# A change to a kernel

A Trainium2 kernel in raw Bass. Each change is traced through the code before it is run; then its result is given, and at the end why.

## The inputs

From the reference program:

~~~python
D_MODEL = 1024
BATCH = 1
SEQ = 1024
DEPTH = 1
HEAD_DIM = 64
N_ATTN_HEADS = 12
ATTN_WIDTH = N_ATTN_HEADS * HEAD_DIM
CONV_CHANNELS = D_MODEL // 4
MIX_WIDTH = ATTN_WIDTH + CONV_CHANNELS
IN_WIDTH = 3 * ATTN_WIDTH + 2 * CONV_CHANNELS
CONV_WIDTH = 31
DILATED_BRANCHES = ((128, 1), (512, 4), (2048, 16))
ATTN_BLOCK = 128
ROPE_THETA = 500000.0
ROPE_DIM = HEAD_DIM // 4
N_EXPERTS = 32
TOP_K = 4
D_FF = D_MODEL
SWIGLU_LIMIT = 7.0
SWIGLU_ALPHA = 1.702
MOE_BLOCK = 128
PLE_DIM = 256
NORM_EPS = 1e-6
kernel_name = "hymba_dilated_conformer_moe_ple_layer"
_drawn_inputs = setup_inputs
def setup_inputs(seed: int = 0) -> dict:
    key = jax.random.key(seed)
    ks = jax.random.split(key, 24)
    f32 = jnp.float32
    nrm = lambda k, shape, scale: jax.random.normal(k, shape, f32) * scale
    gain = lambda k, shape: 1.0 + 0.05 * jax.random.normal(k, shape, f32)
    x = jax.random.normal(ks[0], (BATCH, SEQ, D_MODEL), f32)
    p = jax.random.normal(ks[1], (DEPTH, BATCH, SEQ, PLE_DIM), f32)
    offsets = jax.random.randint(ks[2], (BATCH, 1), 0, 4096, dtype=jnp.int32)
    positions = offsets + jnp.arange(SEQ, dtype=jnp.int32)[None, :]
    return {
        "x": x,
        "p": p,
        "positions": positions,
        "g_mix_pre": gain(ks[3], (DEPTH, D_MODEL)),
        "w_in": nrm(ks[4], (DEPTH, D_MODEL, IN_WIDTH), D_MODEL ** -0.5),
        "w_dw": nrm(ks[5], (DEPTH, CONV_WIDTH, 1, CONV_CHANNELS), CONV_WIDTH ** -0.5),
        "b_dw": nrm(ks[6], (DEPTH, CONV_CHANNELS), 0.01),
        "g_conv_ln": gain(ks[7], (DEPTH, CONV_CHANNELS)),
        "b_conv_ln": nrm(ks[8], (DEPTH, CONV_CHANNELS), 0.01),
        "w_out": nrm(ks[9], (DEPTH, MIX_WIDTH, D_MODEL), MIX_WIDTH ** -0.5),
        "g_mix_post": gain(ks[10], (DEPTH, D_MODEL)),
        "g_ffn_pre": gain(ks[11], (DEPTH, D_MODEL)),
        "w_router": nrm(ks[12], (DEPTH, D_MODEL, N_EXPERTS), D_MODEL ** -0.5),
        "b_router": nrm(ks[13], (DEPTH, N_EXPERTS), 0.01),
        "w_gate_up": nrm(ks[14], (DEPTH, N_EXPERTS, D_MODEL, 2 * D_FF), D_MODEL ** -0.5),
        "b_gate_up": nrm(ks[15], (DEPTH, N_EXPERTS, 2 * D_FF), 0.01),
        "w_down": nrm(ks[16], (DEPTH, N_EXPERTS, D_FF, D_MODEL), D_FF ** -0.5),
        "b_down": nrm(ks[17], (DEPTH, N_EXPERTS, D_MODEL), 0.01),
        "g_ffn_post": gain(ks[18], (DEPTH, D_MODEL)),
        "w_ple": nrm(ks[19], (DEPTH, PLE_DIM, D_MODEL), PLE_DIM ** -0.5),
        "w_ple_gate": nrm(ks[20], (DEPTH, D_MODEL, D_MODEL), D_MODEL ** -0.5),
        "g_ple_post": gain(ks[21], (DEPTH, D_MODEL)),
    }
def setup_inputs(seed=0):
    import zlib
    import numpy as np
    out = dict(_drawn_inputs(seed))
    spreads = {}
    factors = {'b_gate_up': 8.0, 'b_down': 8.0}
    for name, (base, spread) in spreads.items():
        noise = np.random.default_rng([zlib.crc32(name.encode()), seed]).standard_normal(out[name].shape)
        drawn = base * np.exp(spread * noise) if base else spread * noise
        out[name] = __import__('jax').numpy.asarray(drawn.astype(out[name].dtype))
    for name, factor in factors.items():
        out[name] = (out[name] * factor).astype(out[name].dtype)
    return out
~~~

## The kernel

This version passes the check below. Parts that the changes do not touch are left out, as marked.

~~~python
from contextlib import ExitStack
import concourse.bass as bass
from concourse import mybir
P = 128
F32 = mybir.dt.float32
F32R = mybir.dt.float32r
I32 = mybir.dt.int32
U32 = mybir.dt.uint32
ALU = mybir.AluOpType
ACT = mybir.ActivationFunctionType
T = 1024
D = 1024
NT = T // P
KD = D // P
HEADS = 12
HD = 64
AW = HEADS * HD
PAIRS = HEADS // 2
CC = 256
TAPS = 31
TAPS_PER_PAIR = (TAPS - 1) // PAIRS
E = 32
TOPK = 4
DFF = 1024
PLE = 256
EPS = 1e-6
LIMIT = 7.0
ALPHA = 1.702
NEG = -1.0e30
BLK = 2 * P
MAX_ITEMS = E + T * TOPK // (BLK + 1)
MAX_BLOCKS = E + T * TOPK // P
PIECES = 12
RAW = 6
HI = 6
LO = 4
GROUP = 32
TWO_PI = 6.283185307179586
# ... lines 39 to 41 left out
ROUND = 1.5 * 2.0 ** 23
PI_IN = 3.1415925
class Count:
    def __init__(self, start=0):
        self.start, self.n = start, 0
    def up(self, k=1):
        self.n += k
        return self.start + self.n
def layer(nc, x, p_in, positions, g_mix_pre, w_in, w_dw, b_dw, g_conv_ln, b_conv_ln, w_out, g_mix_post,
# ... lines 51 to 53 left out
    with outer:
        stack = [outer]
        def sb(name, shape, dt=F32):
            return stack[-1].enter_context(nc.sbuf_tensor(name, shape, dt))
        def sem(name):
            return outer.enter_context(nc.semaphore(name))
        bank = outer.enter_context(nc.psum_tensor("bank", [P, 8, 512], F32))
        def banks(b, n=1):
            return bank[:, b:b + n, :].rearrange("p b c -> p (b c)")
        h1_dram = nc.dram_tensor("h1_scratch", (T, D), F32, kind="Internal").ap()
        u2_dram = nc.dram_tensor("u2_scratch", (T, D), F32, kind="Internal").ap()
        list_dram = nc.dram_tensor("token_list", (E * T, 1), I32, kind="Internal").ap()
        y_dram = nc.dram_tensor("expert_rows", (MAX_BLOCKS * P, D), F32, kind="Internal").ap()
        bias_dram = nc.dram_tensor("bias_parts", (E, 2, 3 * D), F32, kind="Internal").ap()
        tab_dram = nc.dram_tensor("item_table", (P, 8), I32, kind="Internal").ap()
        cst = sb("cst", [P, 416 + 8])
        ident = cst[:, 0:128]
# ... lines 71 to 78 left out
        small = sb("small", [P, P * 8])
        tab = small[0:1, :].bitcast(I32)
        raw = sb("raw", [P, RAW, 4, 512])
        zeros = sb("zeros", [P, 256])
# ... lines 83 to 86 left out
        mixT = xall
# ... lines 88 to 93 left out
        qraw = sb("qraw", [P, T])
        rotc = sb("rotc", [P, T])
        qsw = sb("qsw", [P, T])
        qT = [sb(f"qT{i}", [P, T]) for i in range(2)]
        kT = [sb(f"kT{i}", [P, T]) for i in range(2)]
        S = [sb(f"S{i}", [P, T]) for i in range(4)]
        PT = sb("PT", [P, 2, 2, 512])
        mlog = sb("mlog", [P, T])
        cosT = sb("cosT", [P, T])
        sinT = sb("sinT", [P, T])
        glu = sb("glu", [P, 2, TAPS - 1 + T])
        conv = sb("conv", [P, 2, T])
        o_sb = small[:, 0:2 * P].rearrange("p (i n) -> p i n", i=2)
        stat = small[:, 2 * P:2 * P + 64]
        gpre = small[:, 320:320 + KD]
        wdw = small[:, 336:336 + 2 * TAPS].rearrange("p (c k) -> p c k", c=2)
        cvec = small[:, 400:406].rearrange("p (k c) -> p k c", k=3)
        wconv = raw[:, 0:2].rearrange("p a b c -> p (a b c)").rearrange("p (k n) -> p k n", k=KD)
        V = raw[:, 0:3].rearrange("p a b c -> p (a b c)").rearrange("p (t n) -> p t n", t=NT)
        wv = xall[:, 0:PAIRS].rearrange("p a b -> p (a b)").rearrange("p (k n) -> p k n", k=KD)
        bias_all = raw[:, 3:6].rearrange("p a b c -> p (a b c)")[0:E, 0:3 * D]
        bias_top = raw[:, 3:6].rearrange("p a b c -> p (a b c)")[0:E, 3 * D:6 * D]
        stack.pop()
        mid.close()
        proj = ExitStack()
# ... lines 119 to 138 left out
        M = sb("M", [P, E])
# ... lines 140 to 206 left out
        zeros_set = sem("zeros_set")
        rows_zero = sem("rows_zero")
# ... lines 209 to 237 left out
        qk_ready = sem("qk_ready")
        v_done = sem("v_done")
        v_ready = sem("v_ready")
        s_done = sem("s_done")
        mask_done = sem("mask_done")
        negmax = sem("negmax")
        exp_done = sem("exp_done")
        pt_done = sem("pt_done")
        pt_act = sem("pt_act")
        pt_dve = sem("pt_dve")
        pv_done = sem("pv_done")
        rden_done = sem("rden_done")
        o_ready = sem("o_ready")
        ot_done = sem("ot_done")
        mix_ready = sem("mix_ready")
        ln_dve = sem("ln_dve")
        ln_pe = sem("ln_pe")
        ln_act = sem("ln_act")
        stage2_end = sem("stage2_end")
        wout_in = sem("wout_in")
        vec3_in = sem("vec3_in")
        xr_in = [sem(f"xr_in{i}") for i in range(2)]
        stage_a = sem("stage_a")
        out_done = sem("out_done")
        a3 = sem("a3")
        d3 = sem("d3")
# ... lines 264 to 323 left out
        EXPERT, ROW, TWO, NTWO, LIVE, BEFORE, START, YROW = range(8)
        ITEM_MAX = {EXPERT: E - 1, ROW: E * T - BLK, TWO: 1, NTWO: MAX_ITEMS, LIVE: 1, BEFORE: MAX_ITEMS,
                    YROW: (MAX_BLOCKS - 2) * P}
        def read(eng, n, what):
            return eng.value_load(tab[0:1, bass.ds(n * 8 + what, 1)], min_val=0, max_val=ITEM_MAX[what])
        def hold(eng, s, value):
            eng.wait_ge(s, value)
            eng.sem_inc(tick, 1)
# ... lines 332 to 334 left out
        TWO_STEP = 37
        TABLE_STEP = 43
        STEPS = PAIRS * NT
        def part(i):
            return 1 if i < 4 else 2
        def width(i, c):
            n = (i + 1) * P
            return min(n, 512) if c == 0 else n - 512
        def chunk(s, c):
            g, i = s // NT, s % NT
            return 12 * g + (i if i < 4 else 2 * i - 4) + c
        def late(s):
            return 4 * (s // NT) + max(s % NT - 4, 0)
        def proj_part(s):
            g, i = s // NT, s % NT
            if i < 6:
                pair, j = g + 1, 1 + i // 2
            else:
                pair, j = g + 2, 0
            return (pair, j) if pair < PAIRS else None
        def group(pair, j):
            return 4 * pair + j
        MEAN = {4 * NT + 6: 0, 4 * NT + 7: 1}
        VAR = {5 * NT + 1: 0, 5 * NT + 2: 1}
        SQUARES, ROOT, AFFINE, GATES, CONV_OUT = 5 * NT, 5 * NT + 3, 5 * NT + 4, 5 * NT + 5, 5 * NT + 6
        def col(v, n):
            return v.rearrange("(k p) -> p k", p=P)
        def expert_piece(sp, e, c, slot):
            dst = raw[:, slot]
            if c < 8:
                j, half = c // 2, c % 2
                rows = w_gate_up[0, bass.ds(e, 1), half * 512:half * 512 + 512, :].rearrange(
                    "e (k p) n -> p (e k) n", p=P)
                sp.dma_start(dst[:, :, 0:256], rows[:, :, j * 256:j * 256 + 256]).then_inc(raw_in[slot], 16)
                sp.dma_start(dst[:, :, 256:512],
                             rows[:, :, DFF + j * 256:DFF + j * 256 + 256]).then_inc(raw_in[slot], 16)
# ... lines 371 to 375 left out
        def raw_value(n, c):
            first = 32
            second = 32 if c % RAW < 2 else 16
            return n * (first + second) + (first if c < RAW else first + second)
        class Items:
            def __init__(self, eng, name, fields):
                self.eng, self.fields = eng, fields
                self.reg = {f: eng.alloc_register(f"{name}_item{f}") for f in fields}
                self.twos = eng.alloc_register(f"{name}_twos")
                eng.reg_mov(self.twos, 0)
                self.ahead(0)
            def ahead(self, n):
                for f in self.fields:
                    self.eng.reg_mov(self.reg[f], read(self.eng, n, f))
            def value(self, f):
                return self.eng.snap(self.reg[f], min_val=0, max_val=ITEM_MAX[f])
# ... lines 392 to 404 left out
        def gate_bank(blocks, b, q):
            return banks(2 * b + q % 2) if len(blocks) == 2 else banks(2 + q % 2)
        def down_bank(b, d):
            return banks(2 * b + d)
        def pool_fin(pool):
            def fetch5(i, s):
                t = 2 * i + s
                hold(pool, rsel_set, t + 1)
                for k in range(TOPK):
                    pool.indirect_dma_start(out=yg[s][:, k], out_offset=None, in_=y_dram,
                                            in_offset=bass.IndirectOffsetOnAxis(ap=rsel[:, s, k:k + 1], axis=0)
                                            ).then_inc(yg_in[s], 16)
            with pool.Fori(0, NT // 2) as i:
                fetch5(i, 0)
                fetch5(i, 1)
        def experts_pe(pe):
            pe.wait_ge(bias_zero, 2)
            def turn_rows(b, k, before):
                pe.wait_ge(xg_in[b], 16 * k + 16)
                if b == 1:
                    pe.wait_ge(xlo_ready[0], before)
                elif before is not None:
                    pe.wait_ge(xlo_ready[1], before)
                for j in range(KD):
                    mm = pe.transpose(banks(4, 2)[:, j * P:j * P + P], xg[:, b, j * P:j * P + P], ident)
                mm.then_inc(xt4_done[b], 1)
            def turn_hidden(b, j, k):
                pe.wait_ge(hid_ready[b], 4 * k + j + 1)
                pe.wait_ge(hlo_ready[b], 4 * k + j)
                for h in range(2):
                    mm = pe.transpose(banks(6 + b)[:, h * P:h * P + P], hid[:, b, j % 2, h * P:h * P + P], ident)
                mm.then_inc(ht_done[b], 1)
            def gate_bank_free(blocks, n, b, q, k, k1):
                if q >= 2:
                    pe.wait_ge(gu_used[b], 4 * k + q - 1)
                elif len(blocks) == 2 and b == 0:
                    pe.wait_ge(y_used[0][q], n)
                else:
                    pe.wait_ge(y_used[1][q], k1)
                    pe.wait_ge(gu_used[0], 4 * n)
            def bias_row(dst, q, b, kind):
                mm = pe.matmul(dst, one_r[:], bsp[:, q * 512:q * 512 + 512], start=True, stop=False)
                if b == 0 and q in (3, 5):
                    mm.then_inc(bias_used[kind], 1)
            def three(dst, stat_hi, stat_lo, b, kt, c, w, last):
                hi, lo = whi[:, c % HI, w], wlo[:, c % LO, w]
                pe.matmul(dst, stat_hi[:, b, kt], hi, start=False, stop=False)
                pe.matmul(dst, stat_lo[:, b, kt], hi, start=False, stop=False)
                return pe.matmul(dst, stat_hi[:, b, kt], lo, start=False, stop=last)
            def gate_piece(blocks, n, b, c, k, k1):
                q, half = c // 2, c % 2
                dst = gate_bank(blocks, b, q)
                if half == 0:
                    gate_bank_free(blocks, n, b, q, k, k1)
                    if q == 0:
                        pe.wait_ge(xlo_ready[b], k + 1)
                        pe.wait_ge(bias_in[0], 16 * n + 16)
                    bias_row(dst, q, b, 0)
                for j in range(4):
                    mm = three(dst, xhi, xlo, b, half * 4 + j, c, j, half == 1 and j == 3)
                return mm
# ... lines 466 to 543 left out
            def ffn_part(i, s):
                t = 2 * i + s
                act.wait_ge(ffn_act, 2 * t)
                act.wait_ge(ffn_dve, F5 * t + 4)
                act.activation(junk5[:], ffn[:], ACT.Square, accum_out=st5[:, s, 0:1]).then_inc(ffn_act, 1)
                act.wait_ge(ffn_dve, F5 * t + 6)
                act.activation(st5[:, s, 2:3], st5[:, s, 1:2], ACT.Sqrt).then_inc(ffn_act, 1)
            def columns5(i, s):
                act.wait_ge(t5_done, 2 * i + s + 1)
                act.activation(h2T[:].rearrange("p k n -> p (k n)"), banks(0, 2), ACT.Copy).then_inc(t5_ready, 1)
                act.activation(pT[:].rearrange("p k n -> p (k n)"), banks(2)[:, 0:2 * P], ACT.Copy).then_inc(t5_ready, 1)
            def gates5(i, s):
                t = 2 * i + s
                act.wait_ge(g5_done, t + 1)
                act.wait_ge(ple_act, 3 * t)
                act.activation(sg5[:], banks(4, 2), ACT.Sigmoid).then_inc(ple_act, 1)
            def ple_part(i, s):
                t = 2 * i + s
                act.wait_ge(ple_read, t + 1)
                act.activation(sg5[:], ple[:], ACT.Square, accum_out=st5[:, s, 3:4]).then_inc(ple_act, 1)
                act.wait_ge(ple_dve, L5 * t + 2)
                act.activation(st5[:, s, 5:6], st5[:, s, 4:5], ACT.Sqrt).then_inc(ple_act, 1)
            def two_tiles(i, s, j, r):
                ffn_part(j, r)
                gates5(i, s)
                columns5(j, r)
                ple_part(i, s)
# ... lines 571 to 581 left out
            def split_lo(n, c):
                dve.wait_ge(hi_ready, PIECES * n + c + 1)
                dve.tensor_tensor(wlo[:, c % LO], raw[:, c % RAW], whi[:, c % HI].bitcast(F32),
                                  ALU.subtract).then_inc(lo_ready, 1)
            def columns(b, k):
                dve.wait_ge(xhi_ready[b], k + 1)
                dve.tensor_tensor(xlo[:, b].rearrange("p k n -> p (k n)"), banks(4, 2),
                                  xhi[:, b].rearrange("p k n -> p (k n)").bitcast(F32),
                                  ALU.subtract).then_inc(xlo_ready[b], 1)
            def clamp(blocks, b, j, k):
                if b == 1:
                    dve.wait_ge(gu_done, 4 * k + j + 1)
                src = gate_bank(blocks, b, j)
                dve.wait_ge(hid_ready[b], 4 * k + j)
                dve.tensor_scalar(gat[:, b], src[:, 0:256], LIMIT, None, ALU.min).then_inc(gat_ready[b], 1)
                dve.tensor_scalar(upc[:, b], src[:, 256:512], LIMIT, -LIMIT, ALU.min, ALU.max).then_inc(gu_used[b], 1)
            def gated(b, j, k):
                dve.wait_ge(sig_done[b], 4 * k + j + 1)
                dve.tensor_tensor(sig[:, b], gat[:, b], sig[:, b], ALU.mult).then_inc(gs_done[b], 1)
                dve.wait_ge(gs_done[b], 4 * k + j + 1)
                if j >= 2:
                    dve.wait_ge(ht_done[b], 4 * k + j - 1)
                else:
                    dve.wait_ge(ht_done[b], 4 * k)
                dve.scalar_tensor_tensor(out=hid[:, b, j % 2], in0=upc[:, b], scalar=1.0, in1=sig[:, b],
                                         op0=ALU.add, op1=ALU.mult).then_inc(hid_ready[b], 1)
            def hidden(b, j, k):
                dve.wait_ge(hhi_ready[b], 4 * k + j + 1)
                dve.tensor_tensor(hlo[:, b, 2 * j:2 * j + 2].rearrange("p k n -> p (k n)"), banks(6 + b)[:, 0:256],
                                  hhi[:, b, 2 * j:2 * j + 2].rearrange("p k n -> p (k n)").bitcast(F32),
                                  ALU.subtract).then_inc(hlo_ready[b], 1)
# ... lines 613 to 651 left out
            def pick(i, s):
                t = 2 * i + s
                dve.tensor_copy(rsel[:, s], row_of[:, bass.ds(t, 1)].rearrange("p t k -> p (t k)")).then_inc(rsel_set, 1)
# ... lines 655 to 703 left out
            def pair5(i, following=True):
                ffn_part(i, 1)
                ple_part(i, 0)
                ffn_part(i + 1, 0, following)
                ple_part(i, 1)
# ... lines 709 to 715 left out
        def _(sp):
# ... lines 717 to 720 left out
            def load_q(g):
                sp.dma_start(wq[:], w_in[0, :, g * P:g * P + P].rearrange("(k p) n -> p k n", p=P)).then_inc(wq_in, 16)
            def load_k(g):
                sp.dma_start(wk[:], w_in[0, :, AW + g * P:AW + g * P + P].rearrange(
                    "(k p) n -> p k n", p=P)).then_inc(wk_in, 16)
            def swap(g, m):
                half = HD // 8
                sp.wait_ge(raw_ready, group(g, 2 * m + 1) + 1)
                sp.wait_ge(qk_ready, 2 * g + m) if g or m else sp.wait_ge(swap_zero, 1)
                for r in (0, HD):
                    sp.dma_start(qsw[r:r + half], qraw[r + half:r + 2 * half]).then_inc(swap_in, 16)
                    sp.dma_start(qsw[r + half:r + 2 * half], qraw[r:r + half]).then_inc(swap_in, 16)
# ... lines 733 to 760 left out
            for c in range(3, RAW):
                expert_piece(sp, 0, c, c)
            sp.wait_ge(pv_done, STEPS)
            for c in range(3):
                expert_piece(sp, 0, c, c)
            sp.wait_ge(stage2_end, 4)
            sp.dma_start(wr[:], w_router[0].rearrange("(k p) n -> p k n", p=P)).then_inc(vec3_in, 16)
            sp.dma_start(br[:], b_router[0].partition_broadcast(P)).then_inc(vec3_in, 16)
# ... lines 769 to 774 left out
            def store3(i, s):
                t = 2 * i + s
                sp.wait_ge(d3, D3 * t + 4)
                sp.dma_start(h1_dram[bass.ds(t * P, P), :], h1[s][:]).then_inc(h1_out[s], 16)
                sp.wait_ge(d3, D3 * t + 7)
                sp.dma_start(u2_dram[bass.ds(t * P, P), :], u2[s][:]).then_inc(u2_out[s], 16)
# ... lines 781 to 795 left out
            def bias_rows(e, k):
                lo, hi = (0, 2 * DFF) if k == 0 else (2 * DFF, 3 * DFF)
                sp.dma_start(bsp[0:2, lo:hi].bitcast(F32),
                             bias_dram[bass.ds(e, 1), :, lo:hi].rearrange("e t n -> (e t) n")).then_inc(bias_in[k], 16)
# ... lines 800 to 832 left out
            def load5(i, s):
                t = 2 * i + s
                sp.dma_start(h2[s][:], h1_dram[bass.ds(t * P, P), :]).then_inc(h5_in[s], 16)
                sp.dma_start(pt[s][:], p_in[0, 0, bass.ds(t * P, P), :]).then_inc(h5_in[s], 16)
            def store5(i, s):
                t = 2 * i + s
                sp.wait_ge(ple_dve, L5 * t + L5)
                sp.dma_start(out[0, bass.ds(t * P, P), :], h2[s][:]).then_inc(out_dma[s], 16)
# ... lines 841 to 852 left out
        def _(pool):
            pool.memset(zeros[:], 0.0).then_inc(zeros_set, 1)
            pool.memset(ones[:], 1.0).then_inc(ones_set, 1)
            pool.memset(glu[:, :, 0:TAPS - 1], 0.0).then_inc(glu_pad, 1)
            pool.memset(qsw[:], 0.0).then_inc(swap_zero, 1)
            pool.dma_start(gpre, col(g_mix_pre[0], KD), allow_slow_non_contiguous=True).then_inc(vec_in, 16)
            pool.dma_start(qT[0][:].bitcast(I32), positions[0].partition_broadcast(P)).then_inc(vec_in, 16)
            for k, v in enumerate((b_dw, g_conv_ln, b_conv_ln)):
                pool.dma_start(cvec[:, k], col(v[0], 2), allow_slow_non_contiguous=True).then_inc(taps_in, 16)
            for c in range(2):
                pool.dma_start(wdw[:, c], w_dw[0, :, 0, c * P:c * P + P].rearrange("k p -> p k"),
                               allow_slow_non_contiguous=True).then_inc(taps_in, 16)
            pool.wait_ge(trig_ready, 2)
            for g in range(PAIRS):
                for m in range(2):
                    pool.wait_ge(raw_ready, group(g, 2 * m + 1) + 1)
                    pool.wait_ge(qk_ready, 2 * g + m)
                    pool.tensor_tensor(rotc[:], qraw[:], cosT[:], ALU.mult).then_inc(cos_part, 1)
            pool.wait_ge(mix_ready, STEPS)
            pool.memset(o_sb[:, 0, 0:1], 0.0).then_inc(stage2_end, 1)
            pool.wait_ge(stage2_end, 4)
            pool.memset(zero_i[:], 0).then_inc(zero_set, 1)
            pool.wait_ge(list_zero, 16)
            with pool.Fori(0, NT) as t:
                hold(pool, d3, D3 * t + D3)
                for k in range(TOPK):
                    pool.indirect_dma_start(out=list_dram, out_offset=bass.IndirectOffsetOnAxis(
                        ap=row_i[:, k:k + 1], axis=0), in_=tid_i[:], in_offset=None).then_inc(ids_out, 16)
            pool.wait_ge(ids_out, 16 * TOPK * NT)
            pool.memset(zero_i[:, 0:1], 0).then_inc(stage3_end, 1)
            pool.wait_ge(stage3_end, 4)
            pool.wait_ge(tab_in, 16)
            for s in range(2):
                pool.wait_ge(u2_out[s], 16 * NT // 2)
            def fetch_rows(n, b, k):
                row = read(pool, n, ROW) + b * P
                pool.wait_ge(xt4_done[b], k)
                pool.dma_start(ids[:, b:b + 1], list_dram[bass.ds(row, P), :]).then_inc(ids_in[b], 16)
                hold(pool, ids_in[b], 16 * k + 16)
                pool.indirect_dma_start(out=xg[:, b], out_offset=None, in_=u2_dram,
                                        in_offset=bass.IndirectOffsetOnAxis(ap=ids[:, b:b + 1], axis=0)
                                        ).then_inc(xg_in[b], 16)
            def prepare(n):
                fetch_rows(n, 0, n)
                with pool.If(read(pool, n, TWO) > 0):
                    fetch_rows(n, 1, read(pool, n, NTWO))
# ... lines 899 to 909 left out
        def _(pe):
# ... lines 911 to 918 left out
            def project(w, first_bank):
                for half in range(2):
                    for k in range(KD):
                        mm = pe.matmul(banks(first_bank + half), w(k), uT[:, k, half * 512:half * 512 + 512],
                                       start=(k == 0), stop=(k == KD - 1))
                return mm
            def qk_part(pair, j, bank_no, k0, k1):
                w, half = (wq, wk)[j // 2], j % 2
                if k0 == 0:
                    pe.wait_ge((wq_in, wk_in)[j // 2], 16 * pair + 16)
                for k in range(k0, k1):
                    mm = pe.matmul(banks(bank_no), w[:, k], uT[:, k, half * 512:half * 512 + 512],
                                   start=(k == 0), stop=(k == KD - 1))
                if k1 == KD:
                    mm.then_inc(proj_done, 1)
# ... lines 934 to 952 left out
            def scores(s):
                g, i = s // NT, s % NT
                if i == 0:
                    pe.wait_ge(qk_ready, 2 * g + 2)
                for c in range(part(i)):
                    n = width(i, c)
                    if c == 0 and s > 0:
                        pe.wait_ge(mask_done, 2 * chunk(s - 1, 0) + 2)
                    elif c == 1 and (i > 4 or g > 0):
                        pe.wait_ge(mask_done, 2 * chunk(s - 1 if i > 4 else s - 5, 1) + 2)
                    for h in range(2):
                        r = slice(h * HD, h * HD + HD)
                        mm = pe.matmul(banks(2 * c + h)[:, 0:n], qT[g % 2][r, i * P:i * P + P],
                                       kT[g % 2][r, c * 512:c * 512 + n], start=True, stop=True)
                    mm.then_inc(s_done, 1)
            def turn_probs(s, c, h):
                i = s % NT
                pe.wait_ge(exp_done, 2 * s + h + 1)
                if c == 1:
                    pe.wait_ge(pt_act, 2 * s + h + 1)
                elif s > 0 and part((s - 1) % NT) == 2:
                    pe.wait_ge(pt_dve, 2 * late(s - 1) + h + 1)
                elif s > 0:
                    pe.wait_ge(pt_act, 2 * (s - 1) + h + 1)
                for k in range(width(i, c) // P):
                    mm = pe.transpose(banks(4 + h)[:, k * P:k * P + P],
                                      S[2 * (s % 2) + h][:, c * 512 + k * P:c * 512 + k * P + P], ident)
                mm.then_inc(pt_done, 1)
            def values(s):
                g, i = s // NT, s % NT
                if s >= 1:
                    pe.wait_ge(mix_ready, s)
                for h in range(2):
                    dst = banks(6)[:, i % 2 * P + h * HD:i % 2 * P + h * HD + HD]
                    pe.wait_ge(pt_act, 2 * s + h + 1)
                    for k in range(i + 1):
                        if k == 4:
                            pe.wait_ge(pt_dve, 2 * late(s) + h + 1)
                        mm = pe.matmul(dst, PT[:, k // 4, h, k % 4 * P:k % 4 * P + P],
                                       V[:, k, g * P + h * HD:g * P + h * HD + HD], start=(k == 0), stop=(k == i))
                mm.then_inc(pv_done, 1)
            def turn_out(s):
                i = s % NT
                pe.wait_ge(o_ready, s + 1)
                pe.transpose(banks(6)[:, 256 + i % 2 * P:256 + i % 2 * P + P], o_sb[:, i % 2], ident).then_inc(ot_done, 1)
            def fill(s, k0, k1):
                what = proj_part(s)
                if what is None:
                    return
                pair, j = what
                base = s % 2 * 4
                if base + k0 == 0:
                    pe.wait_ge(raw_ready, group(pair, j))
                qk_part(pair, j, 7, base + k0, base + k1)
            def conv_mean(half):
                pe.wait_ge(conv_step, 2 * TAPS)
                pe.wait_ge(raw_ready, 4 * PAIRS)
                if half == 1:
                    pe.wait_ge(ln_dve, 2)
                for c in range(2):
                    mm = pe.matmul(banks(7), ones[:], conv[:, c, half * 512:half * 512 + 512], start=(c == 0), stop=(c == 1))
                mm.then_inc(ln_pe, 1)
            def conv_var(half):
                pe.wait_ge(ln_act, 2)
                pe.wait_ge(ln_dve, 4 + half)
                for c in range(2):
                    mm = pe.matmul(banks(7), ones[:], glu[:, c, half * 512:half * 512 + 512], start=(c == 0), stop=(c == 1))
                mm.then_inc(ln_pe, 1)
            pe.wait_ge(v_ready, NT)
            scores(0)
            qk_part(1, 0, 7, 0, KD)
            for s in range(STEPS):
                i = s % NT
                if i < NT - 1:
                    scores(s + 1)
                fill(s, 0, 2)
                if s > 0:
                    turn_out(s - 1)
                for h in range(2):
                    turn_probs(s, 0, h)
                fill(s, 2, 3)
                if part(i) == 2:
                    for h in range(2):
                        turn_probs(s, 1, h)
                if part(i) == 2:
                    values(s)
                    fill(s, 3, 4)
                else:
                    fill(s, 3, 4)
                    values(s)
                if s in MEAN:
                    conv_mean(MEAN[s])
                if s in VAR:
                    conv_var(VAR[s])
                if i == NT - 1 and s + 1 < STEPS:
                    scores(s + 1)
            turn_out(STEPS - 1)
            pe.wait_ge(mix_ready, STEPS)
            pe.wait_ge(ln_dve, 13)
            pe.transpose(banks(7)[:, 0:P], ident, ident).then_inc(stage2_end, 1)
            pe.wait_ge(stage2_end, 4)
            pe.wait_ge(wout_in, 16)
            pe.wait_ge(vec3_in, 64)
            def out_proj(i, s):
                t = 2 * i + s
                pe.wait_ge(stage_a, t + 1)
                if not (isinstance(i, int) and i == 0):
                    pe.wait_ge(d3, D3 * (t - 2) + 3)
                for half in range(2):
                    for k in range(KD):
                        mm = pe.matmul(banks(2 * s + half), mixS[s][:, k], wout[:, k, half * 512:half * 512 + 512],
                                       start=(k == 0), stop=(k == KD - 1))
                mm.then_inc(out_done, 1)
# ... lines 1066 to 1090 left out
            pe.matmul(banks(1)[:, 0:1], tri, item[:, TWO:TWO + 1], start=True, stop=True).then_inc(n2_done, 1)
            pe.transpose(banks(7)[:, 0:P], ident, ident).then_inc(stage3_end, 1)
            pe.wait_ge(stage3_end, 4)
            pe.wait_ge(tab_in, 16)
# ... lines 1095 to 1097 left out
        def _(act):
            def square_x(t):
                act.wait_ge(x_in[t // 2], 32)
                if t >= 2:
                    act.wait_ge(x_stat, t - 1)
                act.activation(PT[:, t % 2].rearrange("p h n -> p (h n)"), xall[:, t], ACT.Square,
                               accum_out=stat[:, t:t + 1]).then_inc(x_stat, 1)
            def scale_x(t):
                act.wait_ge(x_var, 2 * t + 2)
                act.activation(stat[:, 8 + t:9 + t], stat[:, 16 + t:17 + t], ACT.Sqrt).then_inc(x_rstd, 1)
                if t % 2 == 0:
                    act.wait_ge(x_rstd, t + 1)
                    if t >= 4:
                        act.wait_ge(xt_done, t - 3)
                    act.activation(S[t % 4][:], xall[:, t], ACT.Copy, scale=stat[:, 8 + t:9 + t]).then_inc(xn_even, 1)
            square_x(0)
            for t in range(NT):
# ... lines 1115 to 1117 left out
            for c in range(2):
                act.wait_ge(cproj_done, c + 1)
                act.activation(PT[:, c].rearrange("p h n -> p (h n)"), banks(4 * c + 2, 2), ACT.Sigmoid).then_inc(sig_ready, 1)
            act.wait_ge(angle_step, 16)
            act.activation(sinT[:], sinT[:], ACT.Sin).then_inc(trig_ready, 1)
            act.activation(cosT[:], cosT[:], ACT.Sin).then_inc(trig_ready, 1)
            def qk_raw(pair, j, bank_no):
                act.wait_ge(proj_done, group(pair, j) + 1)
                act.wait_ge(qk_ready, 2 * pair + j // 2)
                half = j % 2
                act.activation(qraw[:, half * 512:half * 512 + 512], banks(bank_no), ACT.Copy,
                               scale=HD ** -0.5 if j < 2 else 1.0).then_inc(raw_ready, 1)
            for j in range(4):
                qk_raw(0, j, j)
            for t in range(NT):
                act.wait_ge(v_done, t + 1)
                act.activation(V[:, t], banks(4 + 2 * (t % 2), 2)[:, 0:AW], ACT.Copy).then_inc(v_ready, 1)
                if t == 3:
                    act.wait_ge(bias_raw_in, 48)
                    act.activation(bias_top.bitcast(F32R), bias_all, ACT.Copy).then_inc(bias_hi, 1)
            def exp(s):
                n = (s % NT + 1) * P
                for h in range(2):
                    b = 2 * (s % 2) + h
                    act.wait_ge(negmax, 2 * s + h + 1)
                    act.activation(S[b][:, 0:n], S[b][:, 0:n], ACT.Exp, bias=stat[:, 32 + b:33 + b],
                                   accum_out=stat[:, 36 + b:37 + b]).then_inc(exp_done, 1)
            def probs(s):
                i = s % NT
                n = width(i, 0)
                for h in range(2):
                    act.wait_ge(pt_done, 2 * chunk(s, 0) + h + 1)
                    act.activation(PT[:, 0, h, 0:n], banks(4 + h)[:, 0:n], ACT.Copy).then_inc(pt_act, 1)
            def mix(s):
                g, i = s // NT, s % NT
                act.wait_ge(ot_done, s + 1)
                act.activation(mixT[:, g, i * P:i * P + P], banks(6)[:, 256 + i % 2 * P:256 + i % 2 * P + P],
                               ACT.Copy).then_inc(mix_ready, 1)
            exp(0)
            qk_raw(1, 0, 7)
            act.wait_ge(zeros_set, 1)
            reps = MAX_BLOCKS * D // 256
            act.dma_start(y_dram.rearrange("(p r) (c n) -> p (r c) n", p=P, n=256),
                          zeros[:].unsqueeze(1).to_broadcast([P, reps, 256])).then_inc(rows_zero, 16)
            for s in range(STEPS):
                if s > 0:
                    mix(s - 1)
                probs(s)
                if s % NT < NT - 1:
                    exp(s + 1)
# ... lines 1168 to 1183 left out
            act.wait_ge(ln_act, 5)
            act.activation(stat[:, 52:53], stat[:, 32:33], ACT.Copy).then_inc(stage2_end, 1)
            act.wait_ge(stage2_end, 4)
            def stage_mix(i, s):
                t = 2 * i + s
                if not (isinstance(i, int) and i == 0):
                    act.wait_ge(out_done, t - 1)
                act.activation(mixS[s][:], mixT[:, :, bass.ds(t * P, P)], ACT.Copy).then_inc(stage_a, 1)
            def norms(i, s):
                t = 2 * i + s
# ... lines 1194 to 1203 left out
                act.wait_ge(u2t_done, t + 1)
                act.activation(u2T[:].rearrange("p k n -> p (k n)"), banks(4, 2), ACT.Copy).then_inc(u2t_ready, 1)
            stage_mix(0, 0)
            stage_mix(0, 1)
# ... lines 1208 to 1216 left out
            act.wait_ge(e3, TABLE_STEP)
            act.activation(junk3[:, 0:1], junk3[:, 1:2], ACT.Copy).then_inc(stage3_end, 1)
            act.wait_ge(stage3_end, 4)
            act.wait_ge(tab_in, 16)
            act.wait_ge(rows_zero, 16)
            def split_hi(n, c):
                act.wait_ge(raw_in[c % RAW], raw_value(n, c))
                act.activation(whi[:, c % HI], raw[:, c % RAW], ACT.Copy).then_inc(hi_ready, 1)
            def columns(b, k):
                act.wait_ge(xt4_done[b], k + 1)
                act.activation(xhi[:, b].rearrange("p k n -> p (k n)"), banks(4, 2), ACT.Copy).then_inc(xhi_ready[b], 1)
            def sigmoid(b, j, k):
                act.wait_ge(gat_ready[b], 4 * k + j + 1)
                act.activation(sig[:, b], gat[:, b], ACT.Sigmoid, scale=ALPHA).then_inc(sig_done[b], 1)
            def hidden(b, j, k):
                act.wait_ge(ht_done[b], 4 * k + j + 1)
                act.activation(hhi[:, b, 2 * j:2 * j + 2].rearrange("p k n -> p (k n)"), banks(6 + b)[:, 0:256],
                               ACT.Copy).then_inc(hhi_ready[b], 1)
            def rows_out(n, row, b, d, k):
                if b == 0 and d == 1:
# ... lines 1237 to 1241 left out
                if d == 0:
                    act.wait_ge(y_out[b], 16 * k)
                act.activation(ysb[:, b, d * 512:d * 512 + 512], down_bank(b, d), ACT.Copy).then_inc(y_used[b][d], 1)
                if d == 1:
                    act.wait_ge(y_used[b][1], k + 1)
# ... lines 1247 to 1291 left out
        def _(dve):
            dve.wait_ge(cst_in, 16)
            dve.wait_ge(vec_in, 32)
            def stat_x(t):
                dve.wait_ge(x_stat, t + 1)
                dve.tensor_scalar(stat[:, 24 + t:25 + t], stat[:, t:t + 1], 1.0 / D, EPS, ALU.mult, ALU.add).then_inc(x_var, 1)
                dve.wait_ge(x_var, 2 * t + 1)
                dve.reciprocal(stat[:, 16 + t:17 + t], stat[:, 24 + t:25 + t]).then_inc(x_var, 1)
            def scale_x(t):
                dve.wait_ge(x_rstd, t + 1)
                if t >= 4:
                    dve.wait_ge(xt_done, t - 3)
                dve.tensor_scalar(S[t % 4][:], xall[:, t], stat[:, 8 + t:9 + t], None, ALU.mult).then_inc(xn_odd, 1)
            def columns_x(t):
                dve.wait_ge(xt_done, t + 1)
                dve.tensor_tensor(uT[:, :, t * P:t * P + P],
                                  banks(2 * (t % 4), 2).rearrange("p (k n) -> p k n", k=KD),
                                  gpre.unsqueeze(2).to_broadcast([P, KD, P]), ALU.mult).then_inc(ut_ready, 1)
            for t in range(NT):
                stat_x(t)
# ... lines 1312 to 1320 left out
            dve.wait_ge(angle_step, a.up())
            dve.tensor_scalar(ang[:], posf[:], freq, None, ALU.mult).then_inc(angle_step, 1)
            dve.wait_ge(angle_step, a.up())
            for turn, dst in ((0.0, rs), (0.25, rc)):
# ... lines 1325 to 1336 left out
                dve.wait_ge(angle_step, a.up())
                dve.tensor_scalar(dst[:], dst[:], turn * TWO_PI, PI_IN, ALU.add, ALU.min).then_inc(angle_step, 1)
                dve.wait_ge(angle_step, a.up())
            dve.tensor_scalar(rs[:], rs[:], -PI_IN, None, ALU.max).then_inc(angle_step, 1)
            dve.tensor_scalar(rc[:], rc[:], -PI_IN, None, ALU.max).then_inc(angle_step, 1)
            dve.tensor_reduce(stat[:, 56:57], rotm, mybir.AxisListType.X, ALU.add).then_inc(sign_set, 1)
            dve.wait_ge(glu_pad, 1)
            dve.wait_ge(taps_in, 80)
# ... lines 1345 to 1352 left out
            def tap(j):
                for c in range(2):
                    dve.wait_ge(conv_step, 2 * j + c + 1)
                    dve.scalar_tensor_tensor(out=conv[:, c], in0=glu[:, c, j:j + T], scalar=wdw[:, c, j:j + 1],
                                             in1=conv[:, c], op0=ALU.mult, op1=ALU.add).then_inc(conv_step, 1)
            def rotate(g, m):
                dst = (qT, kT)[m][g % 2]
                dve.wait_ge(swap_in, 64 * (2 * g + m + 1))
                dve.tensor_tensor(dst[:], qsw[:], sinT[:], ALU.mult).then_inc(rot_step, 1)
                dve.wait_ge(rot_step, 2 * g + m + 1)
                dve.wait_ge(cos_part, 2 * g + m + 1)
                dve.tensor_tensor(dst[:], dst[:], rotc[:], ALU.add).then_inc(qk_ready, 1)
            for j in range(TAPS - 1):
                tap(j)
                if j == 2:
                    dve.wait_ge(trig_ready, 1)
                    dve.wait_ge(sign_set, 1)
                    dve.tensor_scalar(sinT[:], sinT[:], stat[:, 56:57], -1.0, ALU.mult, ALU.mult).then_inc(sign_set, 1)
                if j == 6:
                    dve.wait_ge(sign_set, 2)
# ... lines 1373 to 1378 left out
            def mask_max(s):
                i = s % NT
                n = (i + 1) * P
                for c in range(part(i)):
                    w = width(i, c)
                    for h in range(2):
                        b = 2 * (s % 2) + h
                        dve.wait_ge(s_done, chunk(s, c) + 1)
                        if s >= 2:
                            hold(dve, pt_done, 2 * chunk(s - 2, part((s - 2) % NT) - 1) + h + 1)
                        else:
                            hold(dve, ut_ready, NT)
                        mx = stat[:, 40 + 4 * (s % 2) + 2 * c + h:41 + 4 * (s % 2) + 2 * c + h]
                        dve.tensor_tensor_reduce(out=S[b][:, c * 512:c * 512 + w], in0=banks(2 * c + h)[:, 0:w],
                                                 in1=mlog[:, T - n + c * 512:T - n + c * 512 + w], scale=1.0, scalar=NEG,
                                                 op0=ALU.add, op1=ALU.max, accum_out=mx).then_inc(mask_done, 1)
                for h in range(2):
                    b = 2 * (s % 2) + h
                    m0 = 40 + 4 * (s % 2) + h
                    dve.wait_ge(mask_done, 2 * chunk(s, part(i) - 1) + h + 1)
                    if part(i) == 1:
                        dve.tensor_scalar(stat[:, 32 + b:33 + b], stat[:, m0:m0 + 1], -1.0, None, ALU.mult).then_inc(negmax, 1)
                    else:
                        dve.tensor_scalar(stat[:, 32 + b:33 + b], stat[:, m0:m0 + 1], stat[:, m0 + 2:m0 + 3], -1.0,
                                          ALU.max, ALU.mult).then_inc(negmax, 1)
            def probs(s):
                i = s % NT
                n = width(i, 1)
                for h in range(2):
                    dve.wait_ge(pt_done, 2 * chunk(s, 1) + h + 1)
                    dve.tensor_copy(PT[:, 1, h, 0:n], banks(4 + h)[:, 0:n]).then_inc(pt_dve, 1)
            def output(s):
                i = s % NT
                b = 2 * (s % 2)
                dve.wait_ge(exp_done, 2 * s + 2)
                dve.reciprocal(stat[:, 48 + b:50 + b], stat[:, 36 + b:38 + b]).then_inc(rden_done, 1)
                dve.wait_ge(rden_done, s + 1)
                dve.wait_ge(pv_done, s + 1)
                if s >= 2:
                    dve.wait_ge(ot_done, s - 1)
                dve.tensor_tensor(o_sb[:, i % 2].rearrange("p (h d) -> p h d", h=2),
                                  banks(6)[:, i % 2 * P:i % 2 * P + P].rearrange("p (h d) -> p h d", h=2),
                                  stat[:, 48 + b:50 + b].unsqueeze(2).to_broadcast([P, 2, HD]),
                                  ALU.mult).then_inc(o_ready, 1)
            mask_max(0)
            for s in range(STEPS):
                i, g = s % NT, s // NT
                if i < NT - 1:
                    mask_max(s + 1)
                if part(i) == 2:
                    probs(s)
                output(s)
                if i == NT - 1 and s + 1 < STEPS:
                    mask_max(s + 1)
                if i in (2, 6) and g + 1 < PAIRS:
                    rotate(g + 1, i // 4)
                if s in MEAN:
                    half = MEAN[s]
                    dve.wait_ge(ln_pe, half + 1)
                    for c in range(2):
                        src = conv[:, c, half * 512:half * 512 + 512]
                        dve.scalar_tensor_tensor(out=src, in0=banks(7), scalar=-1.0 / CC, in1=src,
                                                 op0=ALU.mult, op1=ALU.add).then_inc(ln_dve, 1)
                if s in VAR:
                    half = VAR[s]
                    dve.wait_ge(ln_pe, half + 3)
                    dve.tensor_scalar(rotc[:, half * 512:half * 512 + 512], banks(7), 1.0 / CC, EPS,
# ... lines 1446 to 1456 left out
                if s == CONV_OUT:
                    for c in range(2):
                        dve.wait_ge(ln_act, 4 + c)
                        dve.tensor_tensor(mixT[:, PAIRS + c], conv[:, c], glu[:, c, 0:T], ALU.mult).then_inc(ln_dve, 1)
            dve.wait_ge(ln_dve, 13)
            dve.wait_ge(mix_ready, STEPS)
            dve.tensor_copy(stat[:, 50:51], stat[:, 48:49]).then_inc(stage2_end, 1)
            dve.wait_ge(stage2_end, 4)
            dve.wait_ge(vec3_in, 64)
            dve.memset(Macc[:], 0.0).then_inc(e3, 1)
            e = Count()
            dve.wait_ge(e3, e.up())
            def tile3(i, s):
# ... lines 1470 to 1504 left out
                for k in range(TOPK):
                    dve.tensor_scalar(hot[:, k], iota_e, topf[:, k:k + 1], None, ALU.is_equal).then_inc(d3, 1)
                dve.wait_ge(d3, n.up(TOPK))
                dve.tensor_tensor(junk32[:, 0:2], hot[:, 0:2], hot[:, 2:4], ALU.add).then_inc(d3, 1)
# ... lines 1509 to 1533 left out
                dve.wait_ge(d3, n.up())
                dve.tensor_scalar(tid_f[:], tid_f[:], float(P), None, ALU.add).then_inc(d3, 1)
                assert n.up() is not None and n.n == D3, n.n
            dve.tensor_copy(tid_f[:], pidx).then_inc(e3, 1)
# ... lines 1538 to 1544 left out
            def step(ins):
                ins.then_inc(e3, 1)
                dve.wait_ge(e3, e.up())
# ... lines 1548 to 1610 left out
_INS = ['x', 'p', 'positions', 'g_mix_pre', 'w_in', 'w_dw', 'b_dw', 'g_conv_ln', 'b_conv_ln', 'w_out', 'g_mix_post',
        'g_ffn_pre', 'w_router', 'b_router', 'w_gate_up', 'b_gate_up', 'w_down', 'b_down', 'g_ffn_post', 'w_ple',
        'w_ple_gate', 'g_ple_post']
_BRANCHES = ((128, 1), (512, 4), (2048, 16))
_ROPE_THETA, _ROPE_DIM = 500000.0, HD // 4
# ... lines 1616 to 1634 left out
def kernel(**inputs):
# ... lines 1636 to 1641 left out
    def give(name, a):
        arrays[f"in_{name}_dram"] = a
        args.append(nc.dram_tensor(f"in_{name}_dram", a.shape, _mybir.dt.from_np(a.dtype), kind="ExternalInput").ap())
# ... lines 1645 to 1648 left out
    args.append(nc.dram_tensor("out_0_dram", (1, T, D), _mybir.dt.float32, kind="ExternalOutput").ap())
# ... lines 1650 to 1653 left out
~~~

## The check

Each version is built for the chip and then run in the instruction-level simulator with its race detector on. The run must end, and the outputs must be finite and agree with the reference within bounds. A version can fail by a data race, a semaphore race, a deadlock, NaN or inf, wrong values, a read of memory that it has not written, or a refusal by the build. The simulator fills memory that was never written with NaN and refuses most reads of bytes that still belong to an earlier tile. The race detector takes semaphore waits and drains, with what follows from them, as order. Queue order serves between TensorE's matmuls and transposes, except in the row-tile case below; on another engine it does not order a compute instruction's write after an earlier compute instruction's read, whatever the distance. It also counts as data races, when nothing orders them, two engines on one PSUM bank and 32-partition quadrant, reads included; two matmuls from different row tiles of one tiling mode into one bank and quadrant; and two Pool instructions in which different Q7 cores both read or both write the same 16 partitions, the cores being counted from each operand's start partition. A wait on an engine's compute instruction covers its earlier compute instructions. Most reads of SBUF or PSUM bytes last written under another tensor's name are refused, padding included.

## Change 1, to the kernel above

~~~diff
--- before.py
+++ after.py
@@ -103,7 +103,6 @@
         sinT = sb("sinT", [P, T])
         glu = sb("glu", [P, 2, TAPS - 1 + T])
         conv = sb("conv", [P, 2, T])
-        o_sb = small[:, 0:2 * P].rearrange("p (i n) -> p i n", i=2)
         stat = small[:, 2 * P:2 * P + 64]
         gpre = small[:, 320:320 + KD]
         wdw = small[:, 336:336 + 2 * TAPS].rearrange("p (c k) -> p c k", c=2)
@@ -247,8 +246,7 @@
         pt_dve = sem("pt_dve")
         pv_done = sem("pv_done")
         rden_done = sem("rden_done")
-        o_ready = sem("o_ready")
-        ot_done = sem("ot_done")
+        norm_done = sem("norm_done")
         mix_ready = sem("mix_ready")
         ln_dve = sem("ln_dve")
         ln_pe = sem("ln_pe")
@@ -869,7 +867,7 @@
                     pool.wait_ge(qk_ready, 2 * g + m)
                     pool.tensor_tensor(rotc[:], qraw[:], cosT[:], ALU.mult).then_inc(cos_part, 1)
             pool.wait_ge(mix_ready, STEPS)
-            pool.memset(o_sb[:, 0, 0:1], 0.0).then_inc(stage2_end, 1)
+            pool.memset(zeros[:, 0:1], 0.0).then_inc(stage2_end, 1)
             pool.wait_ge(stage2_end, 4)
             pool.memset(zero_i[:], 0).then_inc(zero_set, 1)
             pool.wait_ge(list_zero, 16)
@@ -967,7 +965,7 @@
                     mm.then_inc(s_done, 1)
             def turn_probs(s, c, h):
                 i = s % NT
-                pe.wait_ge(exp_done, 2 * s + h + 1)
+                pe.wait_ge(norm_done, 2 * s + h + 1)
                 if c == 1:
                     pe.wait_ge(pt_act, 2 * s + h + 1)
                 elif s > 0 and part((s - 1) % NT) == 2:
@@ -983,18 +981,14 @@
                 if s >= 1:
                     pe.wait_ge(mix_ready, s)
                 for h in range(2):
-                    dst = banks(6)[:, i % 2 * P + h * HD:i % 2 * P + h * HD + HD]
                     pe.wait_ge(pt_act, 2 * s + h + 1)
-                    for k in range(i + 1):
+                for k in range(i + 1):
+                    for h in range(2):
                         if k == 4:
                             pe.wait_ge(pt_dve, 2 * late(s) + h + 1)
-                        mm = pe.matmul(dst, PT[:, k // 4, h, k % 4 * P:k % 4 * P + P],
-                                       V[:, k, g * P + h * HD:g * P + h * HD + HD], start=(k == 0), stop=(k == i))
+                        mm = pe.matmul(banks(6)[h * HD:h * HD + HD, 0:P], V[:, k, g * P + h * HD:g * P + h * HD + HD],
+                                       PT[:, k // 4, h, k % 4 * P:k % 4 * P + P], start=(k == 0), stop=(k == i))
                 mm.then_inc(pv_done, 1)
-            def turn_out(s):
-                i = s % NT
-                pe.wait_ge(o_ready, s + 1)
-                pe.transpose(banks(6)[:, 256 + i % 2 * P:256 + i % 2 * P + P], o_sb[:, i % 2], ident).then_inc(ot_done, 1)
             def fill(s, k0, k1):
                 what = proj_part(s)
                 if what is None:
@@ -1026,8 +1020,6 @@
                 if i < NT - 1:
                     scores(s + 1)
                 fill(s, 0, 2)
-                if s > 0:
-                    turn_out(s - 1)
                 for h in range(2):
                     turn_probs(s, 0, h)
                 fill(s, 2, 3)
@@ -1046,7 +1038,6 @@
                     conv_var(VAR[s])
                 if i == NT - 1 and s + 1 < STEPS:
                     scores(s + 1)
-            turn_out(STEPS - 1)
             pe.wait_ge(mix_ready, STEPS)
             pe.wait_ge(ln_dve, 13)
             pe.transpose(banks(7)[:, 0:P], ident, ident).then_inc(stage2_end, 1)
@@ -1150,9 +1141,8 @@
                     act.activation(PT[:, 0, h, 0:n], banks(4 + h)[:, 0:n], ACT.Copy).then_inc(pt_act, 1)
             def mix(s):
                 g, i = s // NT, s % NT
-                act.wait_ge(ot_done, s + 1)
-                act.activation(mixT[:, g, i * P:i * P + P], banks(6)[:, 256 + i % 2 * P:256 + i % 2 * P + P],
-                               ACT.Copy).then_inc(mix_ready, 1)
+                act.wait_ge(pv_done, s + 1)
+                act.activation(mixT[:, g, i * P:i * P + P], banks(6)[:, 0:P], ACT.Copy).then_inc(mix_ready, 1)
             exp(0)
             qk_raw(1, 0, 7)
             act.wait_ge(zeros_set, 1)
@@ -1407,29 +1397,27 @@
                 for h in range(2):
                     dve.wait_ge(pt_done, 2 * chunk(s, 1) + h + 1)
                     dve.tensor_copy(PT[:, 1, h, 0:n], banks(4 + h)[:, 0:n]).then_inc(pt_dve, 1)
-            def output(s):
-                i = s % NT
+            def normalise(s):
                 b = 2 * (s % 2)
+                n = (s % NT + 1) * P
                 dve.wait_ge(exp_done, 2 * s + 2)
                 dve.reciprocal(stat[:, 48 + b:50 + b], stat[:, 36 + b:38 + b]).then_inc(rden_done, 1)
                 dve.wait_ge(rden_done, s + 1)
-                dve.wait_ge(pv_done, s + 1)
-                if s >= 2:
-                    dve.wait_ge(ot_done, s - 1)
-                dve.tensor_tensor(o_sb[:, i % 2].rearrange("p (h d) -> p h d", h=2),
-                                  banks(6)[:, i % 2 * P:i % 2 * P + P].rearrange("p (h d) -> p h d", h=2),
-                                  stat[:, 48 + b:50 + b].unsqueeze(2).to_broadcast([P, 2, HD]),
-                                  ALU.mult).then_inc(o_ready, 1)
+                for h in range(2):
+                    dve.tensor_scalar(S[b + h][:, 0:n], S[b + h][:, 0:n], stat[:, 48 + b + h:49 + b + h], None,
+                                      ALU.mult).then_inc(norm_done, 1)
             mask_max(0)
+            normalise(0)
             for s in range(STEPS):
                 i, g = s % NT, s // NT
                 if i < NT - 1:
                     mask_max(s + 1)
                 if part(i) == 2:
                     probs(s)
-                output(s)
                 if i == NT - 1 and s + 1 < STEPS:
                     mask_max(s + 1)
+                if s + 1 < STEPS:
+                    normalise(s + 1)
                 if i in (2, 6) and g + 1 < PAIRS:
                     rotate(g + 1, i // 4)
                 if s in MEAN:
~~~

### Trace

1. The hunks, in order.
- `o_sb` (columns 0:256 of `small`) goes.
- Semaphores `o_ready` and `ot_done` go; `norm_done` arrives.
- Pool's stage-end memset moves from `o_sb[:, 0, 0:1]` to `zeros[:, 0:1]`.
- `turn_probs` waits on `norm_done` instead of `exp_done`.
- `values` makes V stationary and PT moving, writes `banks(6)[h*64:h*64+64, 0:128]` and interleaves the heads inside k.
- `turn_out` and its two calls go.
- ACT `mix` waits `pv_done` and copies `banks(6)[:, 0:P]`.
- DVE `output` becomes `normalise`, which scales `S[b+h][:, 0:n]` in place, with one call before the loop and one per trip for s+1.

2. Product shape in `values`. lhsT is `V[:, k, g*P+h*HD : +HD]`, [128 keys, 64]; rhs is the PT slice, [128 keys, 128 queries]. The output is [64 d, 128 queries] at partitions 0 or 64, which is the layout of `mixT[:, g, i*P:i*P+P]`: partition h*64+d, column query. Each softmax row is divided by its sum before transposition, where the old code divided after the product. The values agree up to rounding.

3. Do the two open accumulation groups clear each other? For i=2 the order is k0h0, k0h1, k1h0, k1h1, k2h0, k2h1. The start of h1 comes after the start of h0 in the same bank. The Trainium skill's PSUM page says that `first_mm` clears the bank only on the 32-partition quadrants written, and that groups in different quadrants are independent. h0 writes quadrants 0 and 1; h1 writes 2 and 3. Both use all 128 rows, so different row tiles do not arise. The output start 64 is a valid column tile. Closed.

4. Bank 6 between PE and ACT. There is now one slot at columns 0:128. `values(s)` has `if s >= 1: pe.wait_ge(mix_ready, s)`, so at s=1 it waits for mix(0), at s=20 for mix(19), at s=47 for mix(46). mix(s) waits `pv_done` s+1, incremented on the last matmul (k=i, h=1), which finishes last in TensorE order. At s=0 the earlier user of banks 6 and 7 is the V copy, and `pe.wait_ge(v_ready, NT)` covers it. Closed in both directions.

5. PT slots lost the old waits through `output`. ACT probs(s) rewrites `PT[:, 0]`; mix(s-1) ahead of it waits `pv_done` s, so values(s-1) has read. DVE probs(s) rewrites `PT[:, 1]` after `pt_done` for chunk(s,1); that transpose follows values(s-1) on TensorE, and a wait on it covers the earlier matmuls. For s=5: pt_done 2*chunk(5,1)+1 = 2*7+1 = 15, after values(4). Closed.

6. `normalise` operands. It waits `exp_done` 2s+2, so both S tiles and `stat[36+b:38+b]` are final. The reciprocal is followed by `rden_done` s+1 before its use as pointer scalar. Can the reciprocal of s+2 overwrite `stat[48+b]` while the multiply of s reads it? Queue order does not serve. mask_max(s+2) holds on `pt_done` of step s's last chunk for h=0 and h=1; those transposes waited `norm_done` 2s+h+1. Thus both multiplies have finished. The same chain protects S from mask_max(s+2). At i=7, mask_max(s+1) is still ahead of normalise(s+1), as it is at other i. exp(s+2) rewrites `stat[36+b]` only after a `negmax` later on DVE than the reciprocal of s. Closed.

7. Can the earlier placement of `normalise` deadlock?
- First trip: scores(0), mask_max(0), exp(0) and normalise(0) form a line; then norm_done is 2 and turn_probs(0,0,1), which waits 2, passes. mask_max(1) needs scores(1), which needs mask_done 2 only.
- Trip s=6: DVE waits exp(7), which ACT reaches after probs(6), which needs transposes gated by norm_done 13 and 14, produced on trip 5.
- Trip s=7: DVE does probs(7), then mask_max(8). scores(8) on PE follows values(7), whose waits (pt_act 16, pt_dve 2*late(7)+2 = 8, mix_ready 7) depend on nothing later on DVE.
- The exp(8) call on ACT lies in lines left out.
- Rotate at i=2 follows normalise(3), whose exp(3) ACT issues on trip 2, while raw j=2 is completed by fills on trip 3.
- Trip 39: conv_mean(1) needs ln_dve 2 from trip 38, issued after normalise(39), whose exp(39) is on ACT trip 38. No cycle appears.
- Last trip: `if s + 1 < STEPS` stops normalise at 47; norm_done ends at 96, as turn_probs(47,·,1) asks.

8. `small` columns 0:256 lose their writer. No printed reader of them remains until `tab`, which readers take after `tab_in`. Closed as far as printed.

9. Pool's new memset. Who else touches `zeros[:, 0:1]`? Pool fills it first and increments `zeros_set`. ACT then waits `zeros_set` and issues `act.dma_start(y_dram..., zeros[:].unsqueeze(1).to_broadcast(...)).then_inc(rows_zero, 16)`. That DMA reads every column of `zeros` on all 128 partitions, repeated reps = 64*1024/256 = 256 times.

10. Is that read finished before the new write? Ahead of `pool.memset(zeros[:, 0:1], 0.0)` stands `pool.wait_ge(mix_ready, STEPS)`. `mix_ready` is raised by ACT activations. These follow the DMA's issue on ACT's queue, but issue is not completion: the Trainium skill's DMA page gives only the full completion semaphore as proof that the transfer is over. That semaphore is `rows_zero`. Its printed wait is `act.wait_ge(rows_zero, 16)`, after `stage3_end`, which itself needs Pool to have passed this memset. Part of the ACT loop is left out, but a wait there would make this later one idle. Nothing printed puts the DMA's completion before mix_ready 48.

11. Do the equal values excuse it? The memset writes 0.0 over 0.0, so `y_dram` gets the right data. The check counts unordered accesses, and this is a DMA read against a Pool write of the same 4 bytes on each partition. The old target `o_sb` was not read by this DMA; its readers were behind `mix_ready`. The transfer moves 64*128*1024*4 bytes, 32 MiB, and may well end during attention, but elapsed time is not an order made by semaphores.

12. Forecast: the recast product, the quadrants and the new normalisation chain hold. The one fault found is the stage-end marker written into the source of the long zero-fill DMA, without any wait on `rows_zero`. It is unordered on every schedule by the printed lines, so a data race report is expected, with correct numbers otherwise.

Verdict before the run: it fails with a data race (chance of passing: 10 in 100).

### Result

The version failed with a data race.

~~~text
RaceCondition: Single-core race (core 0)
WRITE(zeros) without proper synchronization with prior op READ(zeros) that updates rows_zero to 16, but this WRITE only waited on rows_zero >= 0. The prior op is SDMA packets on HWDGE queue of Activation (qActDynamicHW) engines 0,1,2,3,4,5,6,7,8,9,10,11,12,13,14,15 (#0 on engine 0).
Prior Instruction I-4370 : ACT DMACopy wait:S[zeros_set]>=1 out=[dt.float32@expert_rows_set:[[256, 32768], [1, 1], [1, 256]]] in=[dt.float32@zeros_set:[[256, 128], [0, 256], [1, 256]]] queue=qActDynamicHW mode=Copy oob_is_err=True cce_op=AluOpType.bypass single_packet=False ant_dge_precooked=False  update:S[rows_zero]+=16
Current Instruction I-666 :  PL Memset wait:S[mix_ready]>=48 out=[dt.float32@zeros_set:[[256, 128], [1, 1]]] mode=Const constant=0  update:S[stage2_end]++1
~~~

## Trying a fix

Steps 9 to 11 found it: I-666 is Pool's moved memset behind `mix_ready` 48, I-4370 is ACT's fill raising `rows_zero`. The marker needs a target outside the transfer; `small[:, 0:1]`, the old bytes, keeps that transfer free to run past the stage.

~~~diff
--- before.py
+++ after.py
@@ -868,5 +868,5 @@
                     pool.tensor_tensor(rotc[:], qraw[:], cosT[:], ALU.mult).then_inc(cos_part, 1)
             pool.wait_ge(mix_ready, STEPS)
-            pool.memset(zeros[:, 0:1], 0.0).then_inc(stage2_end, 1)
+            pool.memset(small[:, 0:1], 0.0).then_inc(stage2_end, 1)
             pool.wait_ge(stage2_end, 4)
             pool.memset(zero_i[:], 0).then_inc(zero_set, 1)
~~~

The fill reads only `zeros`, so the marker no longer meets it. Column 0 of `small` is what `o_sb[:, 0, 0:1]` named, and the new attention code does not touch it. No semaphore count or space total changes. The remaining risk is a fault that the first report hid, likely in the left-out convolution lines or in the new order of `normalise`; the printed waits show none. Chance of passing: 87 in 100.

The patched version passed the check.

The run confirms that moving Pool's marker off `zeros` is enough for this check; the patched version was not run on a chip. The patch cures the fault: the marker no longer writes bytes that the fill reads. It adds no wait and gives up neither the fill's overlap nor any of the attention rewrite. The single edit was the whole patch, so the pass tests it alone. By the printed code, a Pool wait on `rows_zero` 16 ahead of the memset on `zeros` would also order the two, but it would hold the stage end until the fill is over; it was not run.

## Why change 1 failed

The rule that decides the case is on the Trainium skill's DMA page: only the full completion count proves that a transfer has landed, so increments from ACT instructions behind the DMA's issue prove nothing about its reads. Before the change the marker's bytes lay outside the fill's source, and their last reader, the transpose of `turn_out(46)` (step 47 uses the other half of `o_sb`), was ordered ahead of the marker through `ot_done` and `mix_ready`.

On a chip the accesses could overlap, but the memset puts 0.0 over 0.0, so by the code the DMA reads the same bytes; only the checker objects (not run on a chip).

The trace in hindsight. Steps 9 and 10 decided it, and both hold. Step 10 rested partly on left-out ACT lines; the message settles that doubt. The patched version keeps the swapped matmul operands, the interleaved head groups and `normalise`, so its pass settles steps 2 to 7 for this check. The remark in step 7 on raw j=2 has no bearing on the rotate at i=2, which needs j=0 and j=1.

To carry over. When a marker or dummy write is moved to another buffer, list the DMAs issued earlier that read or write the bytes it will touch, and order the write after their full completion count, by its own wait or by a semaphore raised behind such a wait, even if the value written equals the value held. Later compute of the issuing engine does not by itself cover the DMA; it does once that engine has itself waited for the count, or for a semaphore raised behind such a wait. In this kernel, bytes that no such DMA touches need no such wait.
